# A change to a kernel

A Trainium2 kernel in raw Bass. Each change is traced through the code before it is run; then its result is given, and at the end why.

## The inputs

From the reference program:

~~~python
D_MODEL = 1024
BATCH = 1
SEQ = 1024
DEPTH = 1
DEC_BATCH = 8
DEC_SEQ = 4
PAST_LEN = 8192
PAGE_SIZE = 128
MIX_WIDTH = (3 * D_MODEL) // 2
GROUP_WIDTH = MIX_WIDTH // 3
RET_HEADS = 4
RET_DK = GROUP_WIDTH // RET_HEADS
RET_DV = GROUP_WIDTH // RET_HEADS
RET_CHUNK = 128
LRU_WIDTH = GROUP_WIDTH
LRU_BLOCKS = 8
LRU_BLOCK_W = LRU_WIDTH // LRU_BLOCKS
LRU_C = 8.0
CONV_W = 4
SWA_HEADS = 4
SWA_KV_HEADS = 2
SWA_GROUP = SWA_HEADS // SWA_KV_HEADS
SWA_HEAD_DIM = GROUP_WIDTH // SWA_HEADS
WINDOW = 128
NORM_EPS = 1e-6
NEG_INF = -1e30
SPLIT_SIZES = (RET_HEADS * RET_DK, RET_HEADS * RET_DK, RET_HEADS * RET_DV, RET_HEADS * RET_DV,
               LRU_WIDTH, LRU_WIDTH,
               SWA_HEADS * SWA_HEAD_DIM, SWA_KV_HEADS * SWA_HEAD_DIM, SWA_KV_HEADS * SWA_HEAD_DIM,
               SWA_HEADS * SWA_HEAD_DIM)
IN_WIDTH = sum(SPLIT_SIZES)
SPLIT_IDX = tuple(sum(SPLIT_SIZES[:i + 1]) for i in range(len(SPLIT_SIZES) - 1))
_drawn_inputs = setup_inputs
def setup_inputs(seed: int = 0) -> dict:
    key = jax.random.key(seed)
    ks = jax.random.split(key, 24)
    f32 = jnp.float32
    nrm = lambda k, shape: jax.random.normal(k, shape, dtype=f32)
    u = jax.random.uniform(ks[19], (DEPTH, LRU_WIDTH), dtype=f32, minval=0.9, maxval=0.999)
    p = jnp.power(u, 1.0 / LRU_C)
    lru_lambda = jnp.log(p) - jnp.log1p(-p)
    return {
        'x_prompt': nrm(ks[0], (BATCH, SEQ, D_MODEL)),
        'x_sample': nrm(ks[1], (DEC_BATCH, DEC_SEQ, D_MODEL)),
        'state_ret': 0.5 * nrm(ks[2], (DEPTH, DEC_BATCH, RET_HEADS, RET_DK, RET_DV)),
        'state_lru': 0.5 * nrm(ks[3], (DEPTH, DEC_BATCH, LRU_WIDTH)),
        'state_conv': nrm(ks[4], (DEPTH, DEC_BATCH, CONV_W - 1, LRU_WIDTH)),
        'cache_swa_k': nrm(ks[5], (DEPTH, DEC_BATCH, WINDOW, SWA_KV_HEADS, SWA_HEAD_DIM)),
        'cache_swa_v': nrm(ks[6], (DEPTH, DEC_BATCH, WINDOW, SWA_KV_HEADS, SWA_HEAD_DIM)),
        'norm_g': 1.0 + 0.02 * nrm(ks[7], (DEPTH, D_MODEL)),
        'w_in': nrm(ks[8], (DEPTH, D_MODEL, IN_WIDTH)) * D_MODEL ** -0.5,
        'w_out': nrm(ks[9], (DEPTH, MIX_WIDTH, D_MODEL)) * MIX_WIDTH ** -0.5,
        'ret_norm_g': 1.0 + 0.02 * nrm(ks[10], (DEPTH, RET_HEADS * RET_DV)),
        'conv_w': nrm(ks[11], (DEPTH, CONV_W, LRU_WIDTH)) * CONV_W ** -0.5,
        'conv_b': 0.02 * nrm(ks[12], (DEPTH, LRU_WIDTH)),
        'w_rgate': nrm(ks[13], (DEPTH, LRU_BLOCKS, LRU_BLOCK_W, LRU_BLOCK_W)) * LRU_BLOCK_W ** -0.5,
        'b_rgate': 0.02 * nrm(ks[14], (DEPTH, LRU_WIDTH)),
        'w_igate': nrm(ks[15], (DEPTH, LRU_BLOCKS, LRU_BLOCK_W, LRU_BLOCK_W)) * LRU_BLOCK_W ** -0.5,
        'b_igate': 0.02 * nrm(ks[16], (DEPTH, LRU_WIDTH)),
        'lru_lambda': lru_lambda,
        'q_norm_g': 1.0 + 0.02 * nrm(ks[17], (DEPTH, SWA_HEAD_DIM)),
        'k_norm_g': 1.0 + 0.02 * nrm(ks[18], (DEPTH, SWA_HEAD_DIM)),
        'attn_sinks': nrm(ks[20], (DEPTH, SWA_HEADS)),
    }
def setup_inputs(seed=0):
    import zlib
    import numpy as np
    out = dict(_drawn_inputs(seed))
    spreads = {}
    factors = {'ret_norm_g': 23.288,
     'b_rgate': 8.0,
     'b_igate': 7.087,
     'q_norm_g': 49.637,
     'k_norm_g': 9.03,
     'attn_sinks': 64.0}
    for name, (base, spread) in spreads.items():
        noise = np.random.default_rng([zlib.crc32(name.encode()), seed]).standard_normal(out[name].shape)
        drawn = base * np.exp(spread * noise) if base else spread * noise
        out[name] = __import__('jax').numpy.asarray(drawn.astype(out[name].dtype))
    for name, factor in factors.items():
        out[name] = (out[name] * factor).astype(out[name].dtype)
    return out
~~~

## The kernel

This version passes the check below. Parts that the changes do not touch are left out, as marked.

~~~python
from contextlib import ExitStack
import numpy as np
import concourse.bass as bass
from concourse import mybir
F32 = mybir.dt.float32
F32R = mybir.dt.float32r
ALU = mybir.AluOpType
ACT = mybir.ActivationFunctionType
AX = mybir.AxisListType
P = 128
D = 1024
SEQ = 1024
DB, DS = 8, 4
NS = DB * DS
TOK = SEQ + NS
NT = SEQ // P
KD = D // P
GW = 512
H = 4
DH = GW // H
# ... lines 21 to 23 left out
UNIT = 256
NU = W_IN // UNIT
CH = TOK // 3
CONV = 4
WINDOW = 128
EPS = 1e-6
NEG = -1e30
SCALE = DH ** -0.5
LRU_C = 8.0
AKEYS = WINDOW + NS
# ... lines 34 to 53 left out
M_ROWS = (slice(H, KM), slice(0, H))
def m_count(c, piece):
    return 2 * c + piece + 1
PAR = {"ret_g": 0, "conv_w": 4, "conv_b": 20, "b_r": 24, "b_i": 28, "lam": 32, "sink": 36, "sink_s": 40, "norm_g": 42}
N_PAR = 50
C_MASK, C_QDEC, C_KDEC, C_MASKS, C_QDECS, C_VSEL, C_FOLD = 0, 512, 1024, 1028, 1156, 1284, 1292
N_CR = 1324
C_BIASS, C_BIAS = 0, 2 * AKEYS
N_CC = C_BIAS + 4 * P
def layer(nc, io):
    gammas = [float(1.0 - 2.0 ** (-5.0 - h)) for h in range(H)]
    with ExitStack() as ctx:
        def sb(name, shape, dt=F32, scope=ctx):
            return scope.enter_context(nc.sbuf_tensor(name, shape, dt))
# ... lines 68 to 83 left out
        ident = sb("ident", [P, P])
        ones = sb("ones", [P, P])
        par = sb("par", [P, N_PAR])
# ... lines 87 to 89 left out
        stat = sb("stat", [P, 60])
# ... lines 91 to 95 left out
        with ExitStack() as r:
            mixed = sb("mixed", [P, 3 * H, TOK], scope=r)
# ... lines 98 to 102 left out
        with ExitStack() as r:
# ... lines 104 to 114 left out
            S = sb("S", [P, 2, P], scope=r)
# ... lines 116 to 124 left out
        with ExitStack() as r:
            sb("mixed_b", [P, 3 * H, TOK], scope=r)
            XW = 3 + SEQ + DB * 7
            xb = sb("xb", [P, 2, XW], scope=r)
            cv = sb("cv", [P, 2, TOK], scope=r)
            rgs = sb("rg", [P, 2, TOK], scope=r)
            ig = sb("ig", [P, TOK], scope=r)
            aa = sb("aa", [P, TOK], scope=r)
            tt = sb("tt", [P, TOK], scope=r)
            wg = sb("wg", [P, H, P], scope=r)
            igs = [mixed[:, 3 * H - 1, :], ig[:]]
        with ExitStack() as r:
            sb("mixed_c", [P, 3 * H, TOK], scope=r)
            kT = sb("kT", [P, 2, TOK], scope=r)
            v_c = sb("v_c", [P, 2, NT + 1, DH], scope=r)
            cc = sb("cc", [P, N_CC], scope=r)
            qn = sb("qn", [P, 2, 2 * DH], scope=r)
            kn = sb("kn", [P, 2, DH], scope=r)
            qT = sb("qT", [P, 2, 2 * P], scope=r)
            pr = sb("pr", [P, 2, 2, 2 * P + 1], scope=r)
            pT = sb("pT", [P, 2, 4 * P], scope=r)
# ... lines 146 to 151 stand in the diff
            xy = sb("xy", [P, 6, CH], scope=r)
            x_res, y_out = xy[:, 0:3, :], xy[:, 3:6, :]
        pb = [ctx.enter_context(nc.psum_tensor(f"proj{i}", [P, 512], F32)) for i in range(3)]
        bb = [ctx.enter_context(nc.psum_tensor(f"branch{i}", [P, 512], F32)) for i in range(5)]
# ... lines 156 to 158 left out
        names = """par_in ident_in ident_32_in const_in cr_in wg_in cc_in raw_in s0_in kcache_in vcache_in
# ... lines 160 to 164 left out
            scores_done kturn_done masked kdec_set qdec_set vsel_set o_done kv_done s_set cross_done cross_set
            o_ss o_pow o_ms o_root o_set oT_done mix_a
            lam_exp decay_set conv_set gates_done gates_read exp_set m2_set m_set
# ... lines 168 to 175 stand in the diff
        def stat_col(i, n=1):
            return stat[:, i:i + n]
        def proj_bank(g):
# ... lines 179 to 195 left out
        def _(sp):
            def store(dst, src, name):
                sp.dma_start(dst, src).then_inc(S_[name], 16)
# ... lines 199 to 204 left out
            def load_cache(half):
                sp.dma_start(kcT[:].rearrange("p b w -> p (b w)"), io["cache_kT"][half]).then_inc(S_["kcache_in"], 16)
                sp.dma_start(cache[:], io["cache_v"][:, :, half].rearrange("b w d -> w b d")).then_inc(
# ... lines 208 to 212 left out
            for p, (k0, k1) in enumerate(FIRST_PIECES):
                cols = slice(k0 * UNIT, k1 * UNIT)
                sp.dma_start(raw[:, cols], io["w_units"][0][:, cols]).then_inc(S_[f"w0_in{p}"], 16)
                if p == 0:
                    sp.dma_start(par[:], io["params"]).then_inc(S_["par_in"], 16)
# ... lines 218 to 223 left out
            sp.dma_start(ident[:], io["c_ident"]).then_inc(S_["ident_in"], 16)
# ... lines 225 to 229 left out
            for t in range(NT + 1):
                if t >= 3:
                    sp.wait_ge(S_["h_lo_set"], KD * ((t - 3) // 2 + 1))
                src = io["x_prompt"][t * P:(t + 1) * P, :] if t < NT else io["x_sample"]
                sp.dma_start(x_tok[t][0:tile_rows(t), :], src).then_inc(S_[f"xt_in{t}"], 16)
# ... lines 235 to 257 left out
            sp.dma_start(cc[:], io["c_att"][:, 0:N_CC]).then_inc(S_["cc_in"], 16)
# ... lines 259 to 261 left out
            sp.wait_ge(S_["tails_copied"], 1)
            store(io["s_conv"], tail_rows[0:24, :], "stored_tails")
            store(io["s_lru"], tail_rows[24:32, :], "stored_tails")
            store(io["p_conv"], tail_rows[32:35, :], "stored_tails")
            store(io["p_lru"], tail_rows[35:36, :], "stored_tails")
            for half in range(2):
# ... lines 268 to 274 stand in the diff
                    sp.wait_ge(S_["kn_set"], n9 + 1)
                    if t < NT:
                        store(io["p_k"][:, half], kn[:, n9 % 2, :], "stored_kv")
                        store(io["p_v"][:, half], v_c[:, half, t, :], "stored_kv")
                        continue
                    for b in range(DB):
                        rows = slice(b * DS, (b + 1) * DS)
                        store(io["s_k"][b, WINDOW - DS:WINDOW, half], kn[rows, n9 % 2, :], "stored_kv")
                        store(io["s_v"][b, WINDOW - DS:WINDOW, half], v_c[rows, half, t, :], "stored_kv")
# ... lines 284 to 288 left out
            for i, k in enumerate(K_ORDER):
# ... lines 290 to 331 left out
        def _(pe):
# ... lines 333 to 336 left out
            def sample_pass(out, a, b_hi, b_lo, first, last):
                if first:
                    pe.matmul(out[0:2 * NS, :], a, b_hi, start=True, stop=False)
                mm = pe.matmul(out[0:NS, :], a[:, 0:NS], b_lo, start=False, stop=False)
                if not first:
                    mm = pe.matmul(out[0:2 * NS, :], a, b_hi, start=False, stop=last)
                return mm
            def first_unit():
# ... lines 345 to 347 left out
                for c in range(3):
# ... lines 349 to 352 left out
                    for k in range(KD):
# ... lines 354 to 359 left out
                        for mt in range(2):
                            w = [w_part(0, i)[:, k * UNIT + mt * P:k * UNIT + (mt + 1) * P] for i in range(2)]
                            mm = three_pass(banks[mt][:, 0:CH], w[0], w[1], h_hi[:, k, cols], h_lo[:, k, cols],
# ... lines 363 to 365 left out
            def spread_scale():
                pe.wait_ge(S_["diag_set"], 1)
                for r in range(4):
                    rows = slice(32 * r, 32 * r + 32)
# ... lines 370 to 443 left out
            def ret_two_more(m):
# ... lines 445 to 449 left out
                pe.matmul(o[:, 0:NS], cross[:], cr[:, C_FOLD:C_FOLD + NS], start=False, stop=True,
                          skip_group_check=True).then_inc(S_["o_done"], 1)
# ... lines 452 to 454 left out
                for g, out in enumerate(state_banks(m)):
                    rows = slice(32 * g, 32 * g + NS)
                    mm = pe.matmul(out, k_dec[rows, m % 2, :], v_sel[rows, :, :].rearrange("p b d -> p (b d)"),
                                   start=True, stop=True, skip_group_check=True)
                mm.then_inc(S_["kv_done"], 1)
            def ret_three(m):
                hd, c = divmod(m, 9)
                if c < NT:
# ... lines 463 to 465 left out
                    pe.transpose(bb[4][:, 0:P], o_nrm[:, m % 2, :], ident[:]).then_inc(S_["oT_done"], 1)
# ... lines 467 to 472 left out
            def lru_gates(f, cs):
# ... lines 474 to 477 left out
                for c in cs:
                    for part in range(2):
                        q, rows = 2 * c + part, slice(64 * part, 64 * part + 64)
# ... lines 481 to 486 left out
            def turn_tails():
                pe.wait_ge(S_["lru_set"], H)
                pe.wait_ge(S_["gates_read"], 48)
                for f in range(H):
                    mm = pe.transpose(bb[4][0:36, f * P:(f + 1) * P], tails[:, f, :], ident[:])
                mm.then_inc(S_["tails_turned"], 1)
            def turn_k(n9):
# ... lines 494 to 496 left out
                if n9 > 0:
                    pe.wait_ge(S_["kT_set"], n9)
                    if n9 >= 9:
                        pe.wait_ge(S_["qT_set"], 9)
                else:
                    pe.wait_ge(S_["gates_read"], 48)
                pe.transpose(bb[0][:, 0:n], kn[0:n, n9 % 2, :], ident[0:n, 0:n]).then_inc(S_["kT_done"], 1)
            def att_q(n9):
# ... lines 505 to 508 left out
                if n9 > 0:
                    pe.wait_ge(S_["qT_set"], n9)
                for g in range(2):
                    mm = pe.transpose(bb[0][:, g * n:(g + 1) * n], qn[0:n, n9 % 2, g * DH:(g + 1) * DH],
                                      ident[0:n, 0:n])
                mm.then_inc(S_["qT_done"], 1)
            def att_scores(half, t):
                n8 = 8 * half + t
                pe.wait_ge(S_["qT_set"], 9 * half + t + 1)
                if n8 > 0:
                    pe.wait_ge(S_["biased"], n8)
                for g in range(2):
                    lo = P if t == 0 else 0
                    mm = pe.matmul(bb[1][:, g * 2 * P + lo:(g + 1) * 2 * P],
                                   qT[:, (9 * half + t) % 2, g * P:(g + 1) * P],
                                   kT[:, half, (t - 1) * P + lo:(t + 1) * P], start=(g == 0), stop=True,
                                   skip_group_check=True)
                mm.then_inc(S_["sc_done"], 1)
            def att_turn(half, t):
# ... lines 528 to 531 left out
                for kt in range(1 if t == 0 else 0, 2):
                    for g in range(2):
                        mm = pe.transpose(bb[2][:, (kt * 2 + g) * P:(kt * 2 + g + 1) * P],
                                          pr[:, n8 % 2, g, kt * P:(kt + 1) * P], ident[:])
                mm.then_inc(S_["pT_done"], 1)
            def att_values(half, t):
# ... lines 538 to 540 left out
                    pe.wait_ge(S_["mix_c"], n8)
                for kt in range(1 if t == 0 else 0, 2):
                    mm = pe.matmul(bb[3][:, 0:2 * P], v_c[:, half, t - 1 + kt, :],
# ... lines 544 to 590 stand in the diff
                if s % 2 == 0 and 0 <= (s - 4) // 2 < NT:
                    att_scores(half, (s - 4) // 2)
                if s % 2 == 0 and 0 <= (s - 8) // 2 < NT:
# ... lines 594 to 607 stand in the diff
                    if s >= 3:
                        ret_three(base + s - 3)
                    if 1 <= s < 10:
# ... lines 611 to 637 left out
            def out_step(c, f, i):
# ... lines 639 to 647 left out
                rows = slice(f * P, (f + 1) * P)
                mm = three_pass(y_banks[f][:, 0:CH], wo_part(i, 0)[:, rows], wo_part(i, 1)[:, rows],
                                m_hi[:, c % 2, k, :], m_lo[:, k, c * CH:(c + 1) * CH], i == 0, i == KM - 1)
                if i == KM - 1:
                    mm.then_inc(S_["y_done"], 1)
# ... lines 653 to 669 left out
        def _(act):
            def w_hi(u, piece):
# ... lines 672 to 678 left out
                act.activation(w_part(u % 2, 0)[:, cols], raw[:, cols], ACT.Copy).then_inc(S_["w_hi_set"], 1)
            def x_hi(c, k):
# ... lines 681 to 683 left out
                act.activation(h_hi[:, k, c * CH:(c + 1) * CH], xs[c][:, k, :], ACT.Copy,
                               scale=par[:, PAR["norm_g"] + k:PAR["norm_g"] + k + 1]).then_inc(S_["h_hi_set"], 1)
            def x_square(t):
                act.wait_ge(S_[f"xt_in{t}"], 16)
                x = x_tok[t][0:tile_rows(t), :]
                act.activation(x, x, ACT.Square, accum_out=row_ss[0:tile_rows(t), t:t + 1]).then_inc(S_["sq_set"], 1)
            def spread_copy():
                for r in range(5):
                    act.wait_ge(S_["spread"], r + 1)
                    if r < 4:
                        act.activation(rb[:, 0:SEQ].rearrange("p (t r n) -> p r t n", t=NT, r=4)[:, r],
                                       bb[1 + r][:, 0:32 * NT].rearrange("p (t n) -> p t n", t=NT),
                                       ACT.Copy).then_inc(S_["rb_set"], 1)
# ... lines 697 to 715 left out
            def evacuate(u, j):
# ... lines 717 to 722 left out
                if kind == "v":
# ... lines 724 to 726 left out
                    ins = act.activation(v_tok[0:n, i, j, :], bank[0:n, 0:UNIT], ACT.Copy,
                                         scale=rcol[0:n, j:j + 1])
                    if j == NT:
                        ins.then_inc(S_["v_part"], 1)
                        act.wait_ge(S_["v_part"], i + 1)
                        for g in range(1, 4):
                            ins = act.activation(v_tok[g * NS:(g + 1) * NS, i, j, :], v_tok[0:n, i, j, :], ACT.Copy)
                elif kind == "qk":
                    if j == 0 and i >= 2:
                        act.wait_ge(S_["mix_a"], 9 * (i - 1))
                    ins = act.activation(qk[i][:, mt, cols], bank[:, 0:CH], ACT.Copy)
                elif kind in ("gB", "gC"):
# ... lines 739 to 743 left out
                    ins = act.activation(mixed[:, row, cols], bank[:, 0:CH], ACT.Copy)
                ins.then_inc(S_["act_freed"], 1)
            def ret_norm(m):
# ... lines 747 to 750 left out
                if c < NT:
                    act.activation(o_sq[:, 0:P], bb[1 + m % 2][:, 0:P], ACT.Square,
                                   accum_out=stat[:, 4 + m % 2:5 + m % 2]).then_inc(S_["o_ss"], 1)
# ... lines 754 to 756 left out
                    act.activation(o_nrm[:, m % 2, :], bb[1 + m % 2][:, 0:P], ACT.Copy,
                                   scale=stat[:, 8 + m % 2:9 + m % 2]).then_inc(S_["o_set"], 1)
                else:
                    act.activation(o_sq[:, 0:NS], bb[1 + m % 2][:, 0:NS], ACT.Square).then_inc(S_["o_ss"], 1)
                    act.wait_ge(S_["mix_a"], m - 1)
                    act.activation(o_nrm[:, m % 2, 0:NS], bb[1 + m % 2][:, 0:NS], ACT.Copy).then_inc(S_["o_set"], 1)
            def lru_sig(f, cs):
# ... lines 764 to 768 left out
                for c in cs:
                    cols = slice(c * CH, (c + 1) * CH)
                    for part in range(2):
# ... lines 772 to 776 left out
                        act.activation(first, bank[low, 0:CH], ACT.Tanh, bias=b[low], scale=0.5).then_inc(
                            S_["gates_read"], 1)
                        act.activation(second, bank[high, 0:CH], ACT.Tanh, bias=b[high], scale=0.5).then_inc(
                            S_["gates_read"], 1)
            def lru_decay(f):
# ... lines 782 to 785 left out
                act.activation(aa[:], rg, ACT.Exp, bias=sp_t[:, 6, f:f + 1], scale=sp_t[:, 6, f:f + 1]).then_inc(S_["exp_set"], 1)
                act.activation(tt[:], rg, ACT.Tanh, bias=sp_t[:, 7, f:f + 1], scale=sp_t[:, 7, f:f + 1]).then_inc(S_["exp_set"], 1)
# ... lines 788 to 792 left out
            def k_stat(u, j):
# ... lines 794 to 804 left out
                act.activation(junk[0:n, 0:DH], bank[0:n, 0:DH], ACT.Square,
                               accum_out=stat[0:n, 12 + n9 % 2:13 + n9 % 2]).then_inc(S_["k_ss"], 1)
                act.activation(v_c[0:n, half, j, :], bank[0:n, DH:2 * DH], ACT.Copy,
                               scale=rcol[0:n, j:j + 1]).then_inc(S_["k_ss"], 1)
            def k_copy(n9):
# ... lines 810 to 812 left out
                act.activation(kT[:, half, chunk_cols(t)], bb[0][:, 0:n], ACT.Copy).then_inc(S_["kT_set"], 1)
            def q_stat(u, j):
# ... lines 815 to 821 left out
                for i in range(2):
                    act.activation(junk[0:n, i * DH:(i + 1) * DH], proj_bank(g)[0:n, i * DH:(i + 1) * DH], ACT.Square,
                                   accum_out=stat[0:n, 20 + 2 * (n9 % 2) + i:21 + 2 * (n9 % 2) + i]).then_inc(
                                       S_["q_ss"], 1)
            def q_copy(n9):
                n = tile_rows(n9 % 9)
                act.wait_ge(S_["qT_done"], n9 + 1)
                if n9 >= 2:
                    h2, t2 = divmod(n9 - 2, 9)
# ... lines 831 to 837 stand in the diff
                act.wait_ge(S_["mx_set"], n8 + 1)
                lo = P if t == 0 else 0
                c = 32 + 4 * (n8 % 2)
                for g in range(2):
                    act.activation(pr[:, n8 % 2, g, lo:], pr[:, n8 % 2, g, lo:], ACT.Exp,
                                   bias=stat[:, c + g:c + g + 1],
                                   accum_out=stat[:, c + 2 + g:c + 3 + g]).then_inc(S_["ex_set"], 1)
            def att_pcopy(half, t):
# ... lines 846 to 848 left out
                    act.wait_ge(S_["stored_tails"], n_stores["stored_tails"])
                if n8 >= 2:
# ... lines 851 to 869 stand in the diff
                if s % 2 == 1 and 0 <= (s - 9) // 2 < NT:
                    att_pcopy(half, (s - 9) // 2)
# ... lines 872 to 882 stand in the diff
                if u == 1 and s <= NT:
                    x_square(s)
                if (u, s) == (2, 8):
                    act.wait_ge(S_["h_lo_set"], 3 * KD)
                    act.activation(h_samp[:, :, 0:NS], h_hi[:, :, SEQ:TOK].bitcast(F32), ACT.Copy).then_inc(
                        S_["hs_set"], 1)
                    act.activation(h_samp[:, :, NS:], h_lo[:, :, SEQ:TOK].bitcast(F32), ACT.Copy).then_inc(
# ... lines 890 to 923 left out
                if (u, s) == (TAILS_AT[0], TAILS_AT[1] + 1):
                    act.wait_ge(S_["tails_turned"], 1)
                    act.activation(tail_rows[:], bb[4][0:36, :], ACT.Copy).then_inc(S_["tails_copied"], 1)
            def wo_high(i):
                act.wait_ge(S_[f"wo_in{i % 4}"], 16 * (i // 4 + 1))
                act.wait_ge(S_["proj_done"], FIRST_GROUP[NU - 1 if i < 2 else NU])
                act.activation(wo_part(i, 0), wo_raw[i % 4], ACT.Copy).then_inc(S_["w_hi_set"], 1)
            def m_high(c, piece):
                if c == 0 and piece == 0:
                    act.wait_ge(S_["smix_c"], 2)
# ... lines 934 to 939 left out
                rows = M_ROWS[piece]
                act.activation(m_hi[:, c % 2, rows, :], mixed[:, rows, c * CH:(c + 1) * CH], ACT.Copy).then_inc(
                    S_["m_hi_set"], 1)
            def lam_exp():
                act.activation(sp_t[:, 0, :], par[:, PAR["lam"]:PAR["lam"] + H], ACT.Abs).then_inc(
                    S_["chain_a"], 1)
                act.wait_ge(S_["chain_a"], 1)
                act.activation(sp_t[:, 1, :], sp_t[:, 0, :], ACT.Exp, scale=-1.0).then_inc(S_["lam_exp"], 1)
# ... lines 948 to 984 left out
        def _(dve):
            count = [0]
            def link(ins):
                count[0] += 1
                ins.then_inc(S_["chain_v"], 1)
                dve.wait_ge(S_["chain_v"], count[0])
# ... lines 991 to 1133 left out
            def conv(f):
# ... lines 1135 to 1146 left out
                for j in range(1, CONV):
                    dve.scalar_tensor_tensor(out=out_p, in0=xb[:, i, j:j + SEQ], scalar=w[j], in1=out_p,
                                             op0=ALU.mult, op1=ALU.add)
                    last = dve.scalar_tensor_tensor(out=out_s, in0=samp[:, :, j:j + DS], scalar=w[j], in1=out_s,
# ... lines 1151 to 1162 left out
            def lru_scan(f):
# ... lines 1164 to 1177 left out
                dve.tensor_tensor(mixed[:, H + f, :], mixed[:, H + f, :], tt[:], ALU.mult).then_inc(
                    S_["lru_set"], 1)
            def k_norm(u, j):
# ... lines 1181 to 1187 left out
                if n9 == 9:
                    dve.wait_ge(S_["stored_kv"], 16 * (2 + 2 * DB))
# ... lines 1190 to 1192 left out
            def q_norm(u, j):
# ... lines 1194 to 1199 left out
                for i in range(2):
                    c = 24 + 2 * (n9 % 2) + i
                    ins = dve.scalar_tensor_tensor(out=qn[0:n, n9 % 2, i * DH:(i + 1) * DH],
# ... lines 1203 to 1205 left out
                    ins.then_inc(S_["qn_set" if i else "qn_half"], 1)
# ... lines 1207 to 1210 left out
            def m_low(c, piece):
                rows, cols = M_ROWS[piece], slice(c * CH, (c + 1) * CH)
# ... lines 1213 to 1215 left out
            def att_max(half, t):
# ... lines 1217 to 1219 left out
                dve.wait_ge(S_["sc_done"], n8 + 1)
# ... lines 1221 to 1224 left out
                bias = cc[:, C_BIAS:N_CC].rearrange("p (g n) -> p g n", g=2)
                ins = dve.scalar_tensor_tensor(out=pr[:, n8 % 2, :, lo:2 * P],
                                               in0=bb[1][:, :].rearrange("p (g n) -> p g n", g=2)[:, :, lo:],
                                               scalar=SCALE, in1=bias[:, :, lo:], op0=ALU.mult, op1=ALU.add)
                ins.then_inc(S_["biased"], 1)
                dve.wait_ge(S_["biased"], n8 + 1)
                dve.wait_ge(S_["sink_set"], n8 + 1)
                dve.tensor_reduce(stat[:, c:c + 2], pr[:, n8 % 2, :, lo:], AX.X, ALU.max, negate=True).then_inc(
                    S_["mx_set"], 1)
            def att_probs(half, t):
# ... lines 1235 to 1238 left out
                link(dve.reciprocal(stat[:, c + 2:c + 4], stat[:, c + 2:c + 4]))
                for g in range(2):
                    ins = dve.tensor_scalar(pr[:, n8 % 2, g, lo:2 * P], pr[:, n8 % 2, g, lo:2 * P],
                                            stat[:, c + 2 + g:c + 3 + g], None, ALU.mult)
                ins.then_inc(S_["pr_set"], 1)
            def att_mix(half, t):
                n8 = 8 * half + t
                dve.wait_ge(S_["av_done"], n8 + 1)
                m = mixed[:, 2 * H + 2 * half:2 * H + 2 * half + 2, chunk_cols(t)]
                dve.tensor_tensor(m, bb[3][:, 0:2 * P].rearrange("p (g n) -> p g n", g=2), m,
# ... lines 1249 to 1271 stand in the diff
                if s % 2 == 0 and 0 <= (s - 6) // 2 < NT:
                    att_probs(half, (s - 6) // 2)
                if s % 2 == 0 and 0 <= (s - 4) // 2 < NT:
# ... lines 1275 to 1285 stand in the diff
                    w_low(u + 1, w_at(u).index(s - 1))
                if u in RET_UNIT and s < 12:
                    base = 9 * RET_UNIT[u]
# ... lines 1289 to 1368 left out
        def _(pool):
            count = [0]
            def link(ins):
                count[0] += 1
                ins.then_inc(S_["chain_p"], 1)
                pool.wait_ge(S_["chain_p"], count[0])
# ... lines 1375 to 1406 left out
            def ret_root(m):
                hd, c = divmod(m, 9)
                pool.wait_ge(S_["o_ss"], m + 1)
                root(stat[:, 4 + m % 2:5 + m % 2], stat[:, 8 + m % 2:9 + m % 2], P, c).then_inc(S_["o_pow"], 1)
            def sink_column(half, t):
# ... lines 1412 to 1416 left out
                sink = par[:, PAR["sink"] + 2 * half:PAR["sink"] + 2 * half + 2]
                pool.tensor_copy(pr[:, n8 % 2, :, 2 * P], sink).then_inc(S_["sink_set"], 1)
# ... lines 1419 to 1431 left out
            for half in range(2):
                for j in range(NT + 1):
                    n, n9 = tile_rows(j), 9 * half + j
                    pool.wait_ge(S_["k_ss"], 2 * n9 + 1)
                    root(stat[0:n, 12 + n9 % 2:13 + n9 % 2], stat[0:n, 16 + n9 % 2:17 + n9 % 2], n, j).then_inc(
                        S_["k_pow"], 1)
                for j in range(NT + 1):
                    n, n9 = tile_rows(j), 9 * half + j
                    c = 2 * (n9 % 2)
                    pool.wait_ge(S_["q_ss"], 2 * n9 + 2)
# ... lines 1442 to 1447 stand in the diff
    d = i[None, :] - i[:, None]
    cr = np.zeros((P, N_CR))
    for h in range(H):
        cr[:, C_MASK + h * P:C_MASK + (h + 1) * P] = np.where(d >= 0, np.exp(np.maximum(d, 0) * log_g[h]), 0) * SCALE
        cr[:, C_QDEC + h * P:C_QDEC + (h + 1) * P] = np.exp((i + 1) * log_g[h])[None, :]
        cr[:, C_KDEC + h] = np.exp((P - 1 - i) * log_g[h]) * SCALE
        t = np.arange(NS)
        same = (t[:, None] // DS) == (t[None, :] // DS)
        ds = t[None, :] - t[:, None]
        cr[:NS, C_MASKS + h * NS:C_MASKS + (h + 1) * NS] = \
            np.where(same & (ds >= 0), np.exp(np.maximum(ds, 0) * log_g[h]), 0) * SCALE
        cr[:, C_QDECS + h * NS:C_QDECS + (h + 1) * NS] = np.exp((t % DS + 1) * log_g[h])[None, :]
        for b in range(DB):
            g = b // 2
            cr[g * NS:(g + 1) * NS, C_VSEL + 2 * h + b % 2] = \
                (t // DS == b) * np.exp((DS - 1 - t % DS) * log_g[h]) * SCALE
    cr[:, C_FOLD:C_FOLD + NS] = np.tile(np.eye(NS), (4, 1))
    slope = 2.0 ** (-8.0 * np.arange(1, H + 1) / H)
    cc = np.zeros((P, N_CC + 4 * P))
    k = np.arange(2 * P) - P
    dist = i[:, None] - k[None, :]
# ... lines 1469 to 1477 stand in the diff
            for j in range(s + 1):
                row[WINDOW + b * DS + j] = -slope[2 * half + g] * (s - j)
            cc[r, C_BIASS + half * AKEYS:C_BIASS + (half + 1) * AKEYS] = row
    return {"c_ident": np.eye(P, dtype=np.float32), "c_ident_32": np.tile(np.eye(32, dtype=np.float32), (4, 1)),
            "c_ret": cr.astype(np.float32), "c_att": cc.astype(np.float32)}
def laid_out(x):
# ... lines 1484 to 1496 left out
    par = np.zeros((P, N_PAR), np.float32)
    def put(name, rows):
        par[:, PAR[name]:PAR[name] + rows.shape[0]] = rows.T
# ... lines 1500 to 1504 left out
    put("b_i", np.concatenate([b_i[:, 64:], b_r[:, 64:]], axis=1))
    put("lam", f["lru_lambda"].reshape(H, P))
# ... lines 1507 to 1514 stand in the diff
        wg[:64, h] = np.concatenate([r_blocks[2 * h], i_blocks[2 * h]], axis=1)
        wg[64:, h] = np.concatenate([i_blocks[2 * h + 1], r_blocks[2 * h + 1]], axis=1)
    x = np.concatenate([f["x_prompt"].reshape(SEQ, D), f["x_sample"].reshape(NS, D)])
    state = np.concatenate([f["state_conv"].reshape(DB * 3, GW), f["state_lru"].reshape(DB, GW)])
    return {
        "x_prompt": f["x_prompt"].reshape(SEQ, D), "x_sample": f["x_sample"].reshape(NS, D),
        "x_T": x.reshape(3, CH, KD, P).transpose(0, 3, 2, 1).reshape(3, P, KD * CH),
        "state_T": state.reshape(NS, H, P).transpose(2, 1, 0).reshape(P, H * NS),
        "w_units": np.stack(units), "w_out": f["w_out"][0], "params": par,
# ... lines 1524 to 1526 left out
        "cache_kT": f["cache_swa_k"][0].transpose(2, 3, 0, 1).reshape(2, P, DB * WINDOW), "cache_v": f["cache_swa_v"][0], **constants(),
    }
OUTS = {"y_T": (3, KD, P, CH), "p_ret": (H, DH, DH), "p_lru": (1, GW), "p_conv": (3, GW),
        "p_k": (WINDOW, 2, DH), "p_v": (WINDOW, 2, DH), "s_ret": (DB, H, DH, DH), "s_lru": (DB, GW),
        "s_conv": (DB * 3, GW), "s_k": (DB, WINDOW, 2, DH), "s_v": (DB, WINDOW, 2, DH)}
SHAPES = [(1, SEQ, D), (DB, DS, D), (1, 1, H, DH, DH), (1, 1, GW), (1, 1, 3, GW), (1, 1, WINDOW, 2, DH),
          (1, 1, WINDOW, 2, DH), (1, DB, H, DH, DH), (1, DB, GW), (1, DB, 3, GW), (1, DB, WINDOW, 2, DH),
          (1, DB, WINDOW, 2, DH)]
def kernel(**inputs):
# ... lines 1536 to 1539 left out
    io = {k: nc.dram_tensor(k, v.shape, F32, kind="ExternalInput").ap() for k, v in arrays.items()}
    for name, shape in OUTS.items():
        io[name] = nc.dram_tensor(f"out_{name}", shape, F32, kind="ExternalOutput").ap()
# ... lines 1543 to 1547 left out
~~~

## The check

Each version is built for the chip and then run in the instruction-level simulator with its race detector on. The run must end, and the outputs must be finite and agree with the reference within bounds. A version can fail by a data race, a semaphore race, a deadlock, NaN or inf, wrong values, a read of memory that it has not written, or a refusal by the build. The simulator fills memory that was never written with NaN and refuses most reads of bytes that still belong to an earlier tile.

## Change 1, to the kernel above

~~~diff
--- before.py
+++ after.py
@@ -146,6 +146,7 @@
             cache = sb("cache", [P, DB, DH], scope=r)
             kcT = sb("kcT", [P, DB, P], scope=r)
             tail_rows = pT[0:36, 0, :]
+            p_sel = kcT[:, 0:2, :].rearrange("p a n -> p (a n)")
         with ExitStack() as r:
             m_lo = sb("m_lo", [P, KM, TOK], F32R, scope=r)
             m_hi = sb("m_hi", [P, 2, KM, CH], F32R, scope=r)
@@ -168,8 +169,8 @@
             lru_set xb_set a2_set tails_turned tails_copied
             k_ss k_pow kn_set kT_done kT_set q_ss q_pow qn_half qn_set qT_done qT_set
             sc_done biased sink_set mx_set ex_set pr_set pT_done pT_set av_done mix_c
-            ssT_done ssT_part ssT_set ss_done smx_set sex_set spr_set spT_done
-            spT_part spT_set sav_done smix_half smix_c
+            q_zero q_part ss_done smx_set sp_zero sex_set spr_set spT_done
+            spT_part spT_set sav_done so_set so_done smix_half smix_c
             mix_g m_hi_set m_lo_set y_done y_set
             chain_v chain_a chain_p""".split()
         S_ = {n: sem(n) for n in names}
@@ -268,7 +269,7 @@
                 if half:
                     sp.wait_ge(S_["biased"], 8)
                     sp.dma_start(cc[:, C_BIAS:N_CC], io["c_att"][:, N_CC:N_CC + 4 * P]).then_inc(S_["cc_in"], 16)
-                    sp.wait_ge(S_["sav_done"], 1)
+                    sp.wait_ge(S_["so_done"], 1)
                     load_cache(1)
                 for t in (NT - 1, NT):
                     n9 = 9 * half + t
@@ -544,47 +545,45 @@
                                    pT[:, n8 % 2, kt * 2 * P:(kt + 1) * 2 * P], start=(kt == 0 or t == 0),
                                    stop=(kt == 1))
                 mm.then_inc(S_["av_done"], 1)
-            def sample_q(half):
-                return qT[:, (9 * half + NT) % 2, 0:2 * NS].rearrange("p (g b i) -> p b g i", g=2, b=DB)
-            def samp_scores(half, part):
-                if part == 0:
-                    pe.wait_ge(S_["qT_set"], 9 * half + 9)
-                    pe.wait_ge(S_["kcache_in"], 16 * (half + 1))
-                    if half == 0:
-                        pe.wait_ge(S_["tails_copied"], 1)
-                    else:
-                        pe.wait_ge(S_["smix_c"], 1)
-                q = sample_q(half)
-                for b in range(4 * part, 4 * part + 4):
-                    pe.matmul(bb[4][:, 8 * b:8 * b + 8], kcT[:, b, :], q[:, b], start=(b == 0), stop=True,
-                              skip_group_check=True)
-                if part == 0:
-                    return
-                mm = pe.matmul(bb[4][0:NS, 2 * NS:4 * NS], kT[:, half, SEQ:TOK], q, start=False, stop=True,
-                               skip_group_check=True)
-                mm.then_inc(S_["ssT_done"], 1)
-            def samp_turn(half):
-                pe.wait_ge(S_["ssT_set"], half + 1)
-                pe.transpose(bb[4][0:64, 0:P], kcT[:, 0, 0:64], ident[:])
-                pe.transpose(bb[4][0:64, P:P + NS], kcT[0:NS, 0, 64:128], ident[0:NS, 0:NS]).then_inc(
-                    S_["ss_done"], 1)
+            def samp_scores(half):
+                pe.wait_ge(S_["qT_set"], 9 * half + 9)
+                pe.wait_ge(S_["kcache_in"], 16 * (half + 1))
+                if half == 0:
+                    pe.wait_ge(S_["tails_copied"], 1)
+                else:
+                    pe.wait_ge(S_["smix_c"], 1)
+                for e in range(2):
+                    for c in range(4):
+                        b = 2 * c + e
+                        q = qT[:, (9 * half + NT) % 2, NS * b:NS * b + NS]
+                        pe.matmul(bb[4][32 * c:32 * c + 32, 0:P], q, kcT[:, b, :], start=(e == 0), stop=(e == 1),
+                                  skip_group_check=True)
+                for e in range(2):
+                    for c in range(4):
+                        b = 2 * c + e
+                        q = qT[:, (9 * half + NT) % 2, NS * b:NS * b + NS]
+                        mm = pe.matmul(bb[4][32 * c:32 * c + 32, P:P + NS], q, kT[:, half, SEQ:TOK], start=False,
+                                       stop=(e == 1), skip_group_check=True)
+                mm.then_inc(S_["ss_done"], 1)
             def samp_pturn(half):
                 pe.wait_ge(S_["spr_set"], half + 1)
-                ps = kcT[0:64, 2, :]
-                pn = kcT[0:64, 3, 0:NS]
-                pe.transpose(bb[4][:, 0:64], ps, ident[0:64, 0:64])
-                pe.transpose(bb[4][0:NS, 64:128], pn, ident[0:64, 0:64]).then_inc(S_["spT_done"], 1)
-            def samp_values(half, part):
-                if part == 0:
-                    pe.wait_ge(S_["spT_set"], half + 1)
-                    pe.wait_ge(S_["vcache_in"], 16 * (half + 1))
-                    pe.matmul(bb[4][:, 0:64], v_c[0:NS, half, NT, :], kcT[0:NS, 4, 64:128], start=True, stop=False,
-                              skip_group_check=True)
-                for b in ((0, 1), (2, 3, 4), (5, 6, 7))[part]:
-                    mm = pe.matmul(bb[4][:, 8 * b:8 * b + 8], cache[:, b, :], kcT[:, 4, 8 * b:8 * b + 8],
-                                   start=False, stop=(b == DB - 1), skip_group_check=True)
-                if part == 2:
-                    mm.then_inc(S_["sav_done"], 1)
+                pe.transpose(bb[4][:, 0:P], kcT[:, 2, :], ident[:])
+                pe.transpose(bb[4][0:NS, P:2 * P], kcT[:, 3, 0:NS], ident[:]).then_inc(S_["spT_done"], 1)
+            def samp_values(half):
+                pe.wait_ge(S_["spT_set"], half + 1)
+                pe.wait_ge(S_["vcache_in"], 16 * (half + 1))
+                for e in range(2):
+                    for c in range(4):
+                        b = 2 * c + e
+                        pe.matmul(bb[4][32 * c:32 * c + 32, 2 * P:3 * P], p_sel[:, NS * b:NS * b + NS], cache[:, b, :],
+                                  start=(e == 0), stop=False, skip_group_check=True)
+                for c in range(4):
+                    mm = pe.matmul(bb[4][32 * c:32 * c + 32, 2 * P:3 * P], kcT[0:NS, 4, 32 * c:32 * c + 32],
+                                   v_c[0:NS, half, NT, :], start=False, stop=True, skip_group_check=True)
+                mm.then_inc(S_["sav_done"], 1)
+            def samp_oturn(half):
+                pe.wait_ge(S_["so_set"], half + 1)
+                pe.transpose(bb[4][:, 3 * P:4 * P], kcT[:, 7, :], ident[:]).then_inc(S_["so_done"], 1)
             def att_side(half, s):
                 if s % 2 == 1 and 0 <= (s - 3) // 2 <= NT and s >= 3:
                     att_q(9 * half + (s - 3) // 2)
@@ -594,14 +593,14 @@
                     att_turn(half, (s - 8) // 2)
                 if s % 2 == 0 and 0 <= (s - 12) // 2 < NT:
                     att_values(half, (s - 12) // 2)
-                if s in (21, 22):
-                    samp_scores(half, s - 21)
-                if s == 24:
-                    samp_turn(half)
+                if s == 21:
+                    samp_scores(half)
+                if s == 25:
+                    samp_pturn(half)
                 if s == 28:
-                    samp_pturn(half)
-                if s in (30, 31, 32):
-                    samp_values(half, s - 30)
+                    samp_values(half)
+                if s == 30:
+                    samp_oturn(half)
             def side(u, s):
                 if u in RET_UNIT and s < 12:
                     base = 9 * RET_UNIT[u]
@@ -831,7 +830,16 @@
                     if t2 < NT:
                         act.wait_ge(S_["sc_done"], 8 * h2 + t2 + 1)
                     else:
-                        act.wait_ge(S_["ssT_done"], h2 + 1)
+                        act.wait_ge(S_["ss_done"], h2 + 1)
+                if n9 % 9 == NT:
+                    act.wait_ge(S_["q_zero"], n9 // 9 + 1)
+                    q = qT[:, n9 % 2, :].rearrange("p (c x) -> p c x", c=4)
+                    for g in range(2):
+                        src = bb[0][:, g * n:(g + 1) * n].rearrange("p (c e i) -> p c e i", c=4, e=2)
+                        for e in range(2):
+                            ins = act.activation(q[:, :, 40 * e + DS * g:40 * e + DS * g + DS], src[:, :, e], ACT.Copy)
+                            ins.then_inc(S_["qT_set" if g + e == 2 else "q_part"], 1)
+                    return
                 act.activation(qT[:, n9 % 2, 0:2 * n], bb[0][:, 0:2 * n], ACT.Copy).then_inc(S_["qT_set"], 1)
             def att_exp(half, t):
                 n8 = 8 * half + t
@@ -851,19 +859,23 @@
                     act.wait_ge(S_["av_done"], n8 - 1)
                 lo = 2 * P if t == 0 else 0
                 act.activation(pT[:, n8 % 2, lo:], bb[2][:, lo:], ACT.Copy).then_inc(S_["pT_set"], 1)
-            def samp_copy(half):
-                act.wait_ge(S_["ssT_done"], half + 1)
-                act.activation(kcT[:, 0, 0:64], bb[4][:, 0:64], ACT.Copy).then_inc(S_["ssT_part"], 1)
-                act.activation(kcT[0:NS, 0, 64:128], bb[4][0:NS, 64:128], ACT.Copy).then_inc(S_["ssT_set"], 1)
             def samp_exp(half):
                 act.wait_ge(S_["smx_set"], half + 1)
-                act.activation(kcT[0:64, 2:4, :].rearrange("p a n -> p (a n)")[:, 0:AKEYS + 1],
-                               kcT[0:64, 5:7, :].rearrange("p a n -> p (a n)")[:, 0:AKEYS + 1], ACT.Exp,
-                               bias=stat[0:64, 40:41], accum_out=stat[0:64, 41:42]).then_inc(S_["sex_set"], 1)
+                act.activation(kcT[:, 2:4, :].rearrange("p a n -> p (a n)")[:, 0:AKEYS + 1],
+                               kcT[:, 5:7, :].rearrange("p a n -> p (a n)")[:, 0:AKEYS + 1], ACT.Exp,
+                               bias=stat[:, 40:41], accum_out=stat[:, 41:42]).then_inc(S_["sex_set"], 1)
             def samp_pcopy(half):
                 act.wait_ge(S_["spT_done"], half + 1)
-                act.activation(kcT[:, 4, 0:64], bb[4][:, 0:64], ACT.Copy).then_inc(S_["spT_part"], 1)
-                act.activation(kcT[0:NS, 4, 64:128], bb[4][0:NS, 64:128], ACT.Copy).then_inc(S_["spT_set"], 1)
+                act.wait_ge(S_["sp_zero"], half + 1)
+                dst = p_sel.rearrange("p (c x) -> p c x", c=4)
+                src = bb[4][:, 0:P].rearrange("p (c x) -> p c x", c=4)
+                for e in range(2):
+                    act.activation(dst[:, :, 40 * e:40 * e + 8], src[:, :, 8 * e:8 * e + 8], ACT.Copy).then_inc(
+                        S_["spT_part"], 1)
+                act.activation(kcT[0:NS, 4, :], bb[4][0:NS, P:2 * P], ACT.Copy).then_inc(S_["spT_set"], 1)
+            def samp_out(half):
+                act.wait_ge(S_["sav_done"], half + 1)
+                act.activation(kcT[:, 7, :], bb[4][:, 2 * P:3 * P], ACT.Copy).then_inc(S_["so_set"], 1)
             def att_side(half, s):
                 if s % 2 == 0 and s >= 2 and (s - 2) // 2 <= NT:
                     q_copy(9 * half + (s - 2) // 2)
@@ -872,11 +884,11 @@
                 if s % 2 == 1 and 0 <= (s - 5) // 2 < NT:
                     att_exp(half, (s - 5) // 2)
                 if s == 23:
-                    samp_copy(half)
+                    samp_exp(half)
                 if s == 26:
-                    samp_exp(half)
-                if s == 28:
                     samp_pcopy(half)
+                if s == 29:
+                    samp_out(half)
             def side(u, s):
                 if s in w_at(u) and u + 1 < NU:
                     w_hi(u + 1, w_at(u).index(s))
@@ -1249,23 +1261,28 @@
                                   ALU.mult).then_inc(S_["mix_c"], 1)
             def samp_max(half):
                 dve.wait_ge(S_["ss_done"], half + 1)
-                sc = kcT[0:64, 5:7, :].rearrange("p a n -> p (a n)")[:, 0:AKEYS + 1]
-                bias = cc[0:64, C_BIASS + half * AKEYS:C_BIASS + (half + 1) * AKEYS]
-                sink = par[0:64, PAR["sink_s"] + half:PAR["sink_s"] + half + 1]
+                sc = kcT[:, 5:7, :].rearrange("p a n -> p (a n)")[:, 0:AKEYS + 1]
+                bias = cc[:, C_BIASS + half * AKEYS:C_BIASS + (half + 1) * AKEYS]
+                sink = par[:, PAR["sink_s"] + half:PAR["sink_s"] + half + 1]
                 dve.tensor_copy(sc[:, AKEYS:], sink)
-                link(dve.scalar_tensor_tensor(out=sc[:, 0:AKEYS], in0=bb[4][0:64, 0:AKEYS], scalar=SCALE, in1=bias,
+                link(dve.scalar_tensor_tensor(out=sc[:, 0:AKEYS], in0=bb[4][:, 0:AKEYS], scalar=SCALE, in1=bias,
                                               op0=ALU.mult, op1=ALU.add))
-                dve.tensor_reduce(stat[0:64, 40:41], sc, AX.X, ALU.max, negate=True).then_inc(S_["smx_set"], 1)
+                dve.tensor_reduce(stat[:, 40:41], sc, AX.X, ALU.max, negate=True).then_inc(S_["smx_set"], 1)
+                dve.memset(p_sel, 0.0).then_inc(S_["sp_zero"], 1)
+            def samp_qzero(half):
+                dve.wait_ge(S_["sc_done"], 8 * half + 7)
+                dve.memset(qT[:, (9 * half + NT) % 2, :], 0.0).then_inc(S_["q_zero"], 1)
             def samp_probs(half):
                 dve.wait_ge(S_["sex_set"], half + 1)
-                link(dve.reciprocal(stat[0:64, 41:42], stat[0:64, 41:42]))
-                p = kcT[0:64, 2:4, :].rearrange("p a n -> p (a n)")[:, 0:AKEYS]
-                dve.tensor_scalar(p, p, stat[0:64, 41:42], None, ALU.mult).then_inc(S_["spr_set"], 1)
+                link(dve.reciprocal(stat[:, 41:42], stat[:, 41:42]))
+                p = kcT[:, 2:4, :].rearrange("p a n -> p (a n)")[:, 0:AKEYS]
+                dve.tensor_scalar(p, p, stat[:, 41:42], None, ALU.mult).then_inc(S_["spr_set"], 1)
             def samp_mix(half):
-                dve.wait_ge(S_["sav_done"], half + 1)
+                dve.wait_ge(S_["so_done"], half + 1)
                 for g in range(2):
-                    m = mixed[:, 2 * H + 2 * half + g, SEQ:TOK].rearrange("p (b i) -> p b i", b=DB)
-                    o = bb[4][:, 0:64].rearrange("p (b g i) -> p b g i", b=DB, g=2)[:, :, g, :]
+                    m = mixed[:, 2 * H + 2 * half + g, SEQ:TOK].rearrange("p (c e i) -> p c e i", c=4, e=2)
+                    o = bb[4][:, 3 * P:4 * P].rearrange("p (c x) -> p c x", c=4)[:, :, 0:16].rearrange(
+                        "p c (e g i) -> p c e g i", e=2, g=2)[:, :, :, g]
                     ins = dve.tensor_tensor(m, o, m, ALU.mult)
                     ins.then_inc(S_["smix_c" if g else "smix_half"], 1)
             def att_side(half, s):
@@ -1275,11 +1292,13 @@
                     att_max(half, (s - 4) // 2)
                 if s % 2 == 0 and 0 <= (s - 12) // 2 < NT:
                     att_mix(half, (s - 12) // 2)
-                if s == 25:
+                if s == 17:
+                    samp_qzero(half)
+                if s == 22:
                     samp_max(half)
-                if s == 27:
+                if s == 24:
                     samp_probs(half)
-                if s == 33:
+                if s == 31:
                     samp_mix(half)
             def side(u, s):
                 if s - 1 in w_at(u) and u + 1 < NU:
@@ -1442,6 +1461,8 @@
                     root(stat[0:n, 20 + c:22 + c], stat[0:n, 24 + c:26 + c], n, j).then_inc(S_["q_pow"], 1)
                     if j < NT:
                         sink_column(half, j)
+def samp_row(b, g, s):
+    return 32 * (b // 2) + 8 * (b % 2) + DS * g + s
 def constants():
     log_g = np.log1p(-np.power(2.0, -5.0 - np.arange(H)))
     i = np.arange(P)
@@ -1469,9 +1490,9 @@
     for h in range(H):
         cc[:, C_BIAS + h * 2 * P:C_BIAS + (h + 1) * 2 * P] = \
             np.where((dist >= 0) & (dist < WINDOW), -slope[h] * dist, NEG)
-    rows = [(b, g, s) for b in range(DB) for g in range(2) for s in range(DS)]
+    rows = [(samp_row(b, g, s), b, g, s) for b in range(DB) for g in range(2) for s in range(DS)]
     for half in range(2):
-        for r, (b, g, s) in enumerate(rows):
+        for r, b, g, s in rows:
             dist = s + WINDOW - np.arange(WINDOW)
             row = np.full(AKEYS, NEG)
             row[:WINDOW] = np.where(dist < WINDOW, -slope[2 * half + g] * dist, NEG)
@@ -1507,8 +1528,10 @@
     put("norm_g", f["norm_g"].reshape(KD, P))
     par[:, PAR["sink"]:PAR["sink"] + H] = f["attn_sinks"]
     for half in range(2):
-        for r in range(2 * NS):
-            par[r, PAR["sink_s"] + half] = f["attn_sinks"][0, 2 * half + r // DS % 2]
+        for b in range(DB):
+            for g in range(2):
+                r = samp_row(b, g, 0)
+                par[r:r + DS, PAR["sink_s"] + half] = f["attn_sinks"][0, 2 * half + g]
     wg = np.zeros((P, H, P), np.float32)
     r_blocks, i_blocks = f["w_rgate"][0], f["w_igate"][0]
     for h in range(H):
~~~

### Trace

1. Hunks in order.
- `p_sel`: a [128, 256] view over `kcT[:, 0:2, :]`.
- Semaphores: `ssT_*` go; `q_zero`, `q_part`, `sp_zero`, `so_set`, `so_done` are new.
- SP: `load_cache(1)` waits on `so_done` in place of `sav_done`.
- PE: `samp_scores` writes `bb[4]` quadrant c, columns 0:128 and 128:160; `samp_turn` is removed; `samp_pturn` writes columns 0:256; `samp_values` 256:384; `samp_oturn` 384:512.
- PE steps: 21, 25, 28, 30.
- ACT `q_copy`: four strided copies into `qT` for n9 = 8 and 17.
- ACT: `samp_copy` is removed; `samp_exp` on 128 partitions; `samp_pcopy` into `p_sel` and `kcT[0:32, 4]`; `samp_out` into `kcT[:, 7]`; steps 23, 26, 29.
- DVE: `samp_max` on 128 partitions plus a memset of `p_sel`; `samp_qzero`; `samp_probs`; `samp_mix` reads columns 384:512; steps 17, 22, 24, 31.
- Host: `samp_row` places bias and sink rows at 32c + 8e + 4g + s.

2. Layout of `qT`. The view has c = 4, x = 64. The write goes to column 64c + 40e + 4g + i. Batch b = 2c + e reads columns 32b:32b+32 = 64c + 32e onward, so the local column is 8e + 4g + i. For b = 0, g = 1: columns 4:8, rows 4..7. For b = 3 (c = 1, e = 1), g = 0: columns 104:108, local 8:12, rows 40..43, and `samp_row(3, 0, 0)` = 32 + 8 = 40. For b = 7, g = 1: columns 236:240, local 12:16, rows 108..111; `samp_row(7, 1, 0)` = 108. The source column is g·32 + 8c + 4e + i = g·32 + 4b + i, the token order that `att_q` writes. Indices agree.

3. `q_zero`. Slot (9·half + 8) % 2 is 0 for half 0 and 1 for half 1. Its previous holder is n9 = 6 or 15, tile t = 6, read by `att_scores` with n8 = 8·half + 6, which raises `sc_done` to 8·half + 7. That is the value `samp_qzero` waits for. That matmul group waited on `qT_set`, so the earlier ACT write to the slot is also behind it. ACT waits `q_zero >= half + 1` before its four copies. Does it cycle? PE issues those scores at s = 16, needing `biased` from DVE at s = 14; DVE zeroes at s = 17; ACT copies at s = 18. Every wait points to an earlier step.

4. `qT_set`. Only g + e == 2, the last copy, raises it, so the count stays one per n9 and `samp_scores` still waits for 9 and 18. The Trainium skill, PSUM — Partial Sum Buffer, gives the ScalarE and VectorE queues as strict FIFO; the increment sits on the last engine instruction of the four, which write disjoint columns. The next `qT` slot-0 write, n9 = 10, waits `ss_done >= 1`, raised by the last sample matmul.

5. Written-bits in `samp_scores`. The same page says a first matmul clears the bits of the whole bank on the quadrants it writes, and later matmuls add where the bit is set and overwrite where it is clear. e = 0, c = 0..3: `start=True`, each on its own quadrant, M = 32. e = 1 adds on columns 0:128; its non-zero rows are local 8:16, those of e = 0 are 0:8. Second loop: columns 128:160 have clear bits, so e = 0 overwrites and e = 1 adds. All 128 × 160 entries are written; local rows 16:32 hold 0. All have K = 128, so these are column tiles of one row tile, which may share a bank.

6. Padding rows. Their bias is the 0 of `np.zeros`, their sink the 0 in `par`. The row has 161 zeros, max 0, sum 161, probabilities 1/161: finite. `kcT[:, 5:7]` columns 0:161 are written on all partitions by `samp_max` after `ss_done`, when the keys are dead. `samp_exp` writes `kcT[:, 2:4]` columns 0:161, which covers `kcT[:, 2, :]` and `kcT[:, 3, 0:32]` read by `samp_pturn`.

7. `p_sel`. The memset follows the `ss_done` wait on DVE, so keys b = 0, 1 are no longer read. `samp_pcopy` waits `sp_zero >= half + 1`. Source column 32c + 8e + j goes to 64c + 40e + j, local 8e + j in batch 2c + e, as in step 2. The transposes overwrite columns 0:256 after `spr_set`, which follows `biased`-like read of the scores in `samp_max` through `smx_set` and `sex_set`. The first transpose clears the bank's bits; the second writes partitions 0:32, columns 128:256, exactly what ACT copies to `kcT[0:32, 4, :]`.

8. `samp_values`. It waits `spT_set`, on the last ACT read of the bank. e = 0 starts each quadrant, e = 1 adds, then the new-key matmuls add with lhsT [32, 32] and rhs `v_c[0:32, half, 8, :]` [32, 128]. Real rows carry NEG bias on other batches' new keys, so those terms are 0. Padding rows get a finite mean of values that `samp_mix` never reads, since it takes x in 0:16.

9. Is there a bank conflict between the K = 128 and K = 32 writes? Eight full-height matmuls are followed, with no wait, by four K = 32 matmuls into the same bank, quadrant and columns. The Trainium skill, PSUM — Partial Sum Buffer, names the collision for different row tiles of one tiling mode. The four K = 32 matmuls all read partitions 0:32, one row tile, and write four different quadrants. The K = 128 group spans the whole array, overlapping rows 0:32, so it is not a disjoint row tile beside them, and the Trainium skill, TensorE: Matmul & The Clock Gate, has matmuls start and end in program order. The pair is ordered on that basis; it is the least firm closure here.

10. Output turn. `samp_out` waits `sav_done`, writes `kcT[:, 7]` (keys of b = 7, dead since `ss_done`), raises `so_set`. PE transposes into columns 384:512 after that read ends, raises `so_done`. DVE reads column 32c + 8e + 4g + i against `mixed` token 8c + 4e + i. Only one engine touches `bb[4]` at each stage. Half 1 scores wait `smix_c >= 1`.

11. `load_cache(1)`. It overwrites all of `kcT` and `cache`. The last reader of `kcT` is the transpose that raises `so_done`; `sav_done`, `so_set` and every ACT and DVE access to `kcT` lie upstream. `samp_mix` touches neither buffer. SP blocks only until PE step 30 of half 0, which needs nothing later on SP.

12. Removed waits and steps. `ssT_set` guarded the transposes that are gone. The highest step falls from 33 to 31 on DVE and 32 to 30 on PE; the loops that call `att_side` are left out. The semaphore count rises by two. New operands start at partitions 0, 32, 64, 96; no GpSimd or DMA touches PSUM; each DVE instruction has one PSUM input at most.

13. Weighing. No printed line leaves an access unordered, a byte unwritten or an index displaced. The riskiest new access is the K = 32 accumulation of step 9, with the `kcT` reload next, closed by `sp.wait_ge(S_["so_done"], 1)`. The forecast is a pass.

Verdict before the run: it passes the check (chance of passing: 77 in 100).

### Result

The version passed the check. It also gave the right result on a Trainium2 chip.

## Why change 1 passed

A near version failed with a data race:

~~~text
RaceCondition: Single-core race (core 0)
WRITE(kcT) without proper synchronization with prior op WRITE(kcT) that updates kcache_in to 32, but this WRITE only waited on kcache_in >= 16. The prior op is SDMA packets on HWDGE queue of SP (qSPDynamicHW) engines 0,1,2,3,4,5,6,7,8,9,10,11,12,13,14,15 (#88 on engine 0).
Prior Instruction I-198 :  SP DMACopy wait:S[sav_done]>=1 out=[dt.float32@kcT_set:[[1024, 128], [1, 1024]]] in=[dt.float32@cache_kT_set+131072:[[1024, 128], [1, 1024]]] queue=qSPDynamicHW mode=Copy oob_is_err=True cce_op=AluOpType.bypass single_packet=False ant_dge_precooked=True  update:S[kcache_in]+=16
[cut]
~~~

From that version to this one:

~~~diff
--- before.py
+++ after.py
@@ -270,5 +270,5 @@
                     sp.wait_ge(S_["biased"], 8)
                     sp.dma_start(cc[:, C_BIAS:N_CC], io["c_att"][:, N_CC:N_CC + 4 * P]).then_inc(S_["cc_in"], 16)
-                    sp.wait_ge(S_["sav_done"], 1)
+                    sp.wait_ge(S_["so_done"], 1)
                     load_cache(1)
                 for t in (NT - 1, NT):
~~~

The riskiest place is the refill of `kcT` for half 1. `load_cache(1)` overwrites all of `kcT`, which the sample path also uses as scratch. The change adds two late users of slot 7: `samp_out` writes `kcT[:, 7, :]` after `act.wait_ge(S_["sav_done"], half + 1)`, and `samp_oturn` reads it after `so_set`, then raises `so_done`.

In the near version SP waited on `sav_done` >= 1, the same value that releases `samp_out(0)`, so the DMA and that ScalarE write started from one event with nothing between them. The message names the DMA: I-198, `wait:S[sav_done]>=1`, writing `kcT` and taking `kcache_in` to 32, against a write that had seen only `kcache_in >= 16`. The second instruction is cut off; among the printed lines, the only engine write to `kcT` that lies neither before `sav_done` >= 1 nor behind `kcache_in` >= 32 is the activation in `samp_out(0)`. In the kernel before the change `sav_done` was enough, because `samp_values` was the last reader of `kcT`.

`sp.wait_ge(S_["so_done"], 1)` closes it: `so_done` follows `so_set`, which follows `sav_done`, so the write and the read of slot 7 end before the refill is issued.

The rule, that a refill waits for the last access to its buffer, shows in the message, and the Trainium skill (Trainium Architecture — The Big Picture) states that engines are ordered only through semaphores. The near version on a chip: not run.

The trace in hindsight. Step 11 decided it: it named the transpose that raises `so_done` as the last reader of `kcT`; step 13 named the SP wait as the line that closes the reload. Step 8 is wrong in one detail: the padding rows do not get a mean of values, because their columns of `p_sel` stay zero, so they hold only the sum of the 32 new values divided by 161; that is finite and `samp_mix` never reads it. In step 3, the claim that every wait points to an earlier step holds only for the waits it lists: `q_copy` at s = 18 also waits on `qT_done`, which `att_q` raises at s = 19 on PE. Step 7's claim that the first transpose clears the bank's bits rests on a flag that is not printed. Step 13 ranked the K = 32 accumulation of step 9 above the reload; the near version failed on the reload, and the correct run on the chip supports step 9 for this kernel. Step 12 rested on the left-out loops that call `att_side`; the pass settles that steps up to 31 are issued. Step 6 took the zero padding from printed `np.zeros` lines, and step 3 took the `biased` timing from a partly left-out `att_max`.

To carry over. When a change adds later reads or writes to a buffer that a DMA refills, list the new last access under that buffer's name and check that the DMA waits on a semaphore raised after it, not on the one that releases it.
